# A change to a kernel

A Trainium2 kernel in Tile. Each change is traced through the code before it is run; then its result is given, and at the end why.

## The inputs

From the reference program:

~~~python
D_MODEL = 1024
BATCH = 1
SEQ = 128
DEPTH = 1
DEC_BATCH = 1
DEC_SEQ = 1024
PAST_LEN = 128
GRID_W = 64
D_INNER = 2 * D_MODEL
D_SSD = D_INNER // 2
D_CM = D_INNER - D_SSD
SSD_HEAD_DIM = 64
N_SSD_HEADS = D_SSD // SSD_HEAD_DIM
N_SSD_GROUPS = 4
D_STATE = 128
D_CONV = 5
SSD_CHUNK = 128
CM_CHUNK = 128
N_CM_HEADS = 8
CM_HEAD_DIM = D_CM // N_CM_HEADS
D_FF = 4 * D_MODEL
N_MOD = 6
EPS = 1e-6
D_XBC = D_SSD + 2 * N_SSD_GROUPS * D_STATE
D_IN_PROJ = D_SSD + D_XBC + 2 * N_SSD_HEADS + 2 * D_CM
SPLITS = (D_SSD, D_SSD + D_XBC, D_SSD + D_XBC + 2 * N_SSD_HEADS, D_SSD + D_XBC + 2 * N_SSD_HEADS + D_CM)
kernel_name = "hybrid_ssd_chunkmlp_diffusion_step"
_first_inputs = setup_inputs
_narrow_inputs = setup_inputs
~~~

The reference program's inputs, by name, type and shape:

~~~text
x_prompt: float32 [1, 128, 1024]
x_sample: float32 [1, 1024, 1024]
state_ssd: float32 [1, 1, 2, 16, 64, 128]
c: float32 [1, 1024]
c_ctx: float32 [1024]
w_ada: float32 [1, 1024, 6144]
b_ada: float32 [1, 6144]
norm1_g: float32 [1, 1024]
w_in: float32 [1, 1024, 5152]
conv_w: float32 [1, 5, 2048]
conv_b: float32 [1, 2048]
dt_bias: float32 [1, 2, 16]
A_log: float32 [1, 2, 16]
d_skip: float32 [1, 16]
ssd_norm_g: float32 [1, 1024]
cm_ln_g: float32 [1, 1024]
cm_ln_b: float32 [1, 1024]
cm_w_s: float32 [1, 8, 128, 128]
cm_b_s: float32 [1, 8, 128]
w_out: float32 [1, 2048, 1024]
norm2_g: float32 [1, 1024]
w_ff1: float32 [1, 1024, 4096]
w_ff2: float32 [1, 4096, 1024]
final_norm_g: float32 [1024]
~~~

## The kernel

This version passes the check below. Parts that the changes do not touch are left out, as marked.

~~~python
from contextlib import ExitStack
import concourse.bass as bass
import concourse.tile as tile
from concourse import mybir
from concourse.masks import make_identity
from concourse._compat import with_exitstack
F32 = mybir.dt.float32
F32R = mybir.dt.float32r
AF = mybir.ActivationFunctionType
ALU = mybir.AluOpType
AX = mybir.AxisListType
P = 128
D = 1024
KD = 8
TP = 128
TS = 1024
T = TP + TS
NT = T // P
SL = 384
NS = T // SL
NH = 16
EPS = 1e-6
DFF = 4096
NV = 352
FB = 2
NEG = -1.0e9
_COLS = [("b_ada", 48), ("norm1_g", 8), ("norm2_g", 8), ("ssd_norm_g", 8), ("final_norm_g", 8), ("conv_b", 16),
         ("cm_ln_g", 8), ("cm_ln_b", 8), ("c", 8), ("c_ctx", 8), ("d_skip", 8), ("conv_w", 80)]
NCOL = sum(n for _, n in _COLS)
N_PM = 4
LAG_CONV = 4
Y_WEIGH = 3
Y_ST1 = 1
Y_ST2 = 2
Y_FWD = 1
Y_CHUNK = 2
Y_ADA = 3
AT_ADA = 27
AT_ROW = 8
FIRST = 7
LAG_MIX = 8
LAG_DECAY = 8
AT_N = (9, 14)
M_W2 = 4
AT_C = (1, 4)
AHEAD = 1
LO_DVE = "z"
MATS_AT = (0, 4, 8)
U_AT = (0, 2, 5, 7, 8)
TB = 288
NQ = T // (2 * TB)
NB = DFF // P // 4 - 1
SLOT = ((0, 3), (1, 2))
BANK = {1: 0, 2: 0, 7: 1, 4: 1, 5: 2, 3: 2, 6: 3}
W_OF = {1: 6, 2: 0, 4: 1, 5: 2, 6: 3, 7: 4, 3: 5}
H_OF = {1: 0, 2: 1, 3: 2, 5: 3, 6: 4, 7: 5, 4: 6}
RAW = ((0,1), (1,0), (0, 1))
W0 = (((0, 2),), ((2, 3), (3, 4)), ((4, 6),), ((6, 8),))
KG = ((0, 3), (3, 6), (6, 8))
def cut(c0, c1):
    if c0 < TP < c1:
        return [(c0, TP, 0), (TP, c1, 1)]
    return [(c0, c1, int(c0 >= TP))]
def parts(s):
    return cut(s * SL, (s + 1) * SL)
def scols(s):
    return slice(s * SL, (s + 1) * SL)
def cc(c):
    return slice(c * P + 4, c * P + 4 + P) if c else slice(0, P)
@with_exitstack
def hybrid_layer(ctx, tc, i, y_out, st_out):
    nc = tc.nc
    PS = bass.MemoryType.PSUM
    PE = mybir.EngineType.PE
    cst = ctx.enter_context(tc.tile_pool(name="cst", bufs=1))
    dr = ctx.enter_context(tc.tile_pool(name="dr", bufs=1, space=bass.MemoryType.DRAM))
    held = ExitStack()
    wp = held.enter_context(tc.tile_pool(name="wp", bufs=2, reuse_waits="tile"))
    hp = held.enter_context(tc.tile_pool(name="hp", bufs=6, reuse_waits="tile"))
    pm = held.enter_context(tc.tile_pool(name="pm", bufs=N_PM, space=PS, reuse_waits="tile"))
    pq = held.enter_context(tc.tile_pool(name="pq", bufs=1, space=PS, reuse_waits="tile"))
    stack = ExitStack()
    pools = {}
    def phase(side="left", **sizes):
        nonlocal stack
        stack.close()
        stack = ExitStack()
        for nm in list(pools):
            if nm not in ("x1", "sq"):
                del pools[nm]
        for nm, n in sizes.items():
            pools[nm] = stack.enter_context(tc.tile_pool(name=nm, bufs=n, side=side, reuse_waits="tile"))
    def tl(tag, name, shape, dtype=F32):
        return pools[tag].tile([P] + list(shape), dtype, tag=tag, name=name)
    def big(name, shape, dtype=F32):
        return tl("b", name, shape, dtype)
    def med(name, shape=(SL,)):
        return tl("m", name, shape)
    def hpair(name):
        return tuple(hp.tile([P, KD, SL], F32R, tag="h", name=f"{name}{x}") for x in "hl")
    def mps(name="acc", w=SL):
        return pm.tile([P, 512], F32, tag="acc", name=name)[:, :w]
    def bank(tag, name, shape):
        return pq.tile([P] + list(shape), F32, tag=tag, name=name, bufs={"tp": 2, "S": 1, "y": 5 - N_PM}[tag])
    xT_d = dr.tile([NS, P, KD, SL], F32, name="xT_d")
    mix_d = dr.tile([P, KD, T], F32, name="mix_d")
    xc_d = [dr.tile([P, T], F32, name=f"xc_d{k}") for k in range(KD)]
    y_d = [dr.tile([P, 2, T], F32, name=f"y_d{g}") for g in range(4)]
    yz_d = [dr.tile([P, T], F32, name=f"yz_d{k}") for k in range(KD)]
    ycm_d = [dr.tile([P, T], F32, name=f"ycm_d{k}") for k in range(KD)]
    sq_d = dr.tile([P, T], F32, name="sq_d")
    arow_d = dr.tile([NT, 32, P], F32, name="arow_d")
    x1_d = dr.tile([P, KD, T], F32, name="x1_d")
    hid_d = [dr.tile([NQ, 7, P, 2, 2, TB], F32, name=f"hid_d{n}") for n in range(NB)]
    end_d = [dr.tile([2, P, T], F32, name=f"end_d{n}") for n in range(4)]
    vec = cst.tile([P, NCOL], F32, name="vec")
    nc.sync.dma_start(vec, i["vec"])
    eps_t = cst.tile([P, 1], F32, name="eps_t")
    nc.vector.memset(eps_t, EPS)
    ones = cst.tile([P, P], F32, name="ones")
    nc.vector.memset(ones, 1.0)
    ident = cst.tile([P, P], F32, name="ident")
    make_identity(nc, ident)
    off = {}
    r0 = 0
    for nm, n in _COLS:
        off[nm] = (r0, n)
        r0 += n
    def vcols(nm):
        return vec[:, off[nm][0]:off[nm][0] + off[nm][1]]
    def vcol(nm, k):
        return vec[:, off[nm][0] + k:off[nm][0] + k + 1]
    modT = cst.tile([P, 48, 2], F32, name="modT")
    gain1 = cst.tile([P, KD, 2], F32, name="gain1")
    gain2 = cst.tile([P, KD, 2], F32, name="gain2")
    g_half = cst.tile([P, KD], F32, name="g_half")
    dtr, lcol, wst, atot = (cst.tile([P, NT, 32], F32, name=nm) for nm in ("dtr", "lcol", "wst", "atot"))
    def split(hi, lo, src, lo_eng):
        nc.scalar.copy(hi, src)
        lo_eng.tensor_tensor(out=lo, in0=src, in1=hi.bitcast(F32), op=ALU.subtract)
    def wtile(src, name, tag="w", lo_eng=None):
        if tag == "w":
            raw = wp.tile([P, KD, P], F32, tag="raw", name=name + "r", bufs=2)
            hi, lo = (wp.tile([P, KD, P], F32R, tag="w", name=name + x, bufs=4) for x in "hl")
        else:
            raw = tl(tag + "r", name + "r", (KD, P))
            hi, lo = (tl(tag, name + x, (KD, P), F32R) for x in "hl")
        nc.sync.dma_start(raw, src)
        split(hi, lo, raw, lo_eng or nc.gpsimd)
        return hi, lo
    def product(ps, w, act, beside=None):
        wh, wl = w
        ah, al = act
        n = 0
        for k in range(KD):
            for a, b in ((wh, ah), (wh, al), (wl, ah)):
                nc.tensor.matmul(ps, a[:, k, :], b[:, k, :], start=n == 0, stop=n == 3 * KD - 1)
                n += 1
                if beside and n % KD == 0:
                    beside()
    def rms_factor(reds, name):
        w = reds[0].shape[-1]
        ps = mps(name + "p", w)
        for n, r in enumerate(reds):
            nc.tensor.matmul(ps, ones, r, start=n == 0, stop=n == len(reds) - 1)
        rs = med(name + "s", (w,))
        nc.scalar.activation(rs, ps, AF.Sqrt, bias=eps_t, scale=1.0 / D)
        nc.vector.reciprocal(rs, rs)
        return rs
    def modulate(xk, s, gain, sh0, hs, rs, ks=range(KD)):
        c0 = s * SL
        for a, b, v in parts(s):
            r = slice(a - c0, b - c0)
            for k in ks:
                o = med("hn")[:, :b - a]
                nc.vector.scalar_tensor_tensor(out=o, in0=xk[k][:, r], scalar=gain[:, k, v:v + 1], in1=rs[:, r],
                                               op0=ALU.mult, op1=ALU.mult)
                nc.scalar.activation(hs[0][:, k, r], o, AF.Identity, bias=modT[:, sh0 + k, v:v + 1])
                nc.vector.scalar_tensor_tensor(out=hs[1][:, k, r], in0=o, scalar=modT[:, sh0 + k, v:v + 1],
                                               in1=hs[0][:, k, r].bitcast(F32), op0=ALU.add, op1=ALU.subtract)
    phase(b=14, vg=4, m=4, xm=2, wa=2, ws=2, tab=1, cond=1, am=1)
    tab = tl("tab", "tab", (320,))
    nc.sync.dma_start(tab, i["sincos"])
    cw = cst.tile([P, 80], F32, name="cw")
    nc.vector.tensor_scalar(out=cw, in0=vcols("conv_w"), scalar1=0.5, scalar2=None, op0=ALU.mult)
    cbh = cst.tile([P, 16], F32, name="cbh")
# ... lines 187 to 190 left out
    for v, nm in ((0, "c_ctx"), (1, "c")):
        th = cst.tile([P, KD], F32, name=f"th{v}")
        nc.scalar.activation(th, vcols(nm), AF.Tanh, scale=0.5)
# ... lines 194 to 197 left out
        ps = bank("y", "adaps", (256,))
# ... lines 199 to 222 left out
    def ada(r):
        ps = bank("S", "adaps", (512,))
        for k in range(KD):
            for j2 in range(2):
                wa = tl("wa", "wa", (D,)) if j2 else wp.tile([P, D], F32, tag="raw", name="wa", bufs=2)
# ... lines 228 to 234 left out
        am = wp.tile([P, 512], F32, tag="raw", name="am", bufs=2)
# ... lines 236 to 241 left out
        for v in range(2):
            nc.vector.tensor_tensor(
                out=modT[:, 16 * r:16 * r + 16, v].rearrange("p (j q) -> p j q", q=4),
                in0=tq.rearrange("p q (j e) -> p j q e", e=32)[:, :, :, v],
                in1=vcols("b_ada")[:, 16 * r:16 * r + 16].rearrange("p (j q) -> p j q", q=4), op=ALU.add)
    def mkgain(g, sc0, nm):
        for v in range(2):
            nc.vector.scalar_tensor_tensor(out=g[:, :, v], in0=modT[:, sc0:sc0 + 8, v], scalar=1.0,
                                           in1=vcols(nm), op0=ALU.add, op1=ALU.mult)
    def place(x, k, s, eng):
        for a, b, v in parts(s):
            if v == 0:
                continue
            o = x[:, a - s * SL:b - s * SL].rearrange("p (r c) -> p r c", c=64)
            r0, r1 = (a - TP) // 64, (b - TP) // 64
            if k < 4:
                pos = tab[:, k * 16 + r0:k * 16 + r1].unsqueeze(2).to_broadcast([P, r1 - r0, 64])
            else:
                pos = tab[:, 64 * (k - 3):64 * (k - 2)].unsqueeze(1).to_broadcast([P, r1 - r0, 64])
            eng.tensor_tensor(out=o, in0=o, in1=pos, op=ALU.add)
    def square(x, acc):
        sq = med("sq")
        nc.scalar.activation(sq, x, AF.Square)
        if acc is not None:
            nc.vector.tensor_tensor(out=sq, in0=sq, in1=acc, op=ALU.add)
        return sq
    def first_norm(s):
        acc = None
        if s < 2:
            x = hp.tile([P, KD, SL], F32, tag="h", name=f"x{s}")
# ... lines 272 to 290 left out
    xk, acc = first_norm(0)
    rs = rms_factor([acc], "n")
    wv = []
    def wv_tiles(n):
        for a, b in KG:
            if n == 0 and a < 6:
                wv.append([wp.tile([P, 3, NV], F32R, tag="w", name="wv" + x, bufs=4) for x in "hl"])
            else:
                wv.append([big("wv" + x, (3, NV), F32R) for x in "hl"])
    def load_wv(n, pieces, eng=nc.gpsimd):
        for a, b in pieces:
            wh, wl = wv[3 * n + a // 3]
            r = slice(a % 3, a % 3 + b - a)
            raw = tl("wa", "vraw", (3, NV)) if RAW[n][a % len(RAW[n])] else wp.tile([P, 3, NV], F32, tag="raw", name="vraw", bufs=2)
            raw = raw[:, :b - a, :]
            d = nc.sync.dma_start(raw, i["w_v"][n, :, a:b, :])
            split(wh[:, r, :], wl[:, r, :], raw, eng)
        return d.ins
    region = ExitStack()
    region.enter_context(tc.manual_schedule(engines={PE}))
# ... lines 311 to 313 left out
    def spawn(gen, delay, kind=0):
        work.append([clock[0] + delay, gen, kind])
# ... lines 316 to 328 left out
    def wait_for(key):
        while key not in done:
            yield -1
    def v_products(n, k, js, pss, s):
        for j, ps in zip(js, pss):
            tt = slice(j * P, (j + 1) * P)
            a, b = h[s][0][:, k, tt], h[s][1][:, k, tt]
            wh, wl = (x[:, k % 3, :] for x in wv[3 * n + k // 3])
            for e, (x, w) in enumerate(((a, wh), (a, wl), (b, wh))):
                nc.tensor.matmul(ps[:, :NV], x, w, start=k == e == 0, stop=k == KD - 1 and e == 2)
            clock[1] += 3
            if clock[1] >= KD:
                clock[1] -= KD
                tick()
    early_ps = [[mps("vps") for _ in range(3)], [bank("S", "vps", (NV,)), bank("tp", "vps", (NV,)), mps("vps")]]
    row = cst.tile([P, 64 + NH], F32, name="row")
    todo = [(n, k) for q in range(0, KD, 2) for n in range(2) for k in (q, q + 1)]
    t = 0
    for q in range(4):
        for _ in first_ada(q):
# ... lines 349 to 362 left out
        x1 = first_norm(1)
# ... lines 364 to 370 left out
    def row_sums():
        for q in range(2):
            ps = bank("tp", "rps", (4, P))
            nc.tensor.matmul(ps, ones, wsT[:, 4 * q:4 * q + 4, :], start=True, stop=True)
            for j in range(4):
                k = 4 * q + j
                nc.vector.scalar_tensor_tensor(out=bsb[:, k, :], in0=ps[:, j, :], scalar=vcol("cm_ln_b", k),
                                               in1=bsb[:, k, :], op0=ALU.mult, op1=ALU.add)
            yield 3
    def x_stores():
        for s, x in ((0, xk), (1, x1[0])):
            for k in range(KD):
                nc.sync.dma_start(xT_d[s, :, k, :], x[k])
    def next_norm(s, xk, acc):
        rs = rms_factor([acc], "n")
        modulate(xk, s, gain1, 0, h[s], rs)
        yield 1
    def later_ada():
        yield from ada(1)
        yield from ada(2)
        mkgain(gain2, 32, "norm2_g")
    def mix(s, vgs):
        mv = wp.tile([P, 3, 2], F32, tag="mv", name="mv")
        for j in range(3):
            st6 = wp.tile([P, 2, 6], F32, tag="st6", name="st6")
# ... lines 396 to 398 left out
        rstd = wp.tile([P, 3], F32, tag="rstd", name="rstd")
# ... lines 400 to 420 left out
        A, t0, t1, t2 = (x.rearrange("p c h -> p (c h)") for x in (dtr, wst, atot, lcol))
# ... lines 422 to 445 left out
        def dirs(t, d):
            return t.rearrange("p c (g d e) -> p (c g) d e", d=2, e=4)[:, :, d, :]
# ... lines 448 to 452 left out
        ps = bank("y", "tps", (NT, 32))
        nc.tensor.matmul(ps, ones, atot, start=True, stop=True)
# ... lines 455 to 461 left out
        for c0 in range(0, NT, 3):
# ... lines 463 to 503 left out
    first = []
# ... lines 505 to 509 left out
    phase(xtm=1, mask=1, st=6, M=3, xw=1, xs=6, hf=2, yo=2, cb=1, H=2, B=2, cv=4, xp=2, m=2)
# ... lines 511 to 518 left out
    def conv(kind, g, m, xp):
        acc = tl("cv", "cv", (1156,))
# ... lines 521 to 528 left out
        G = groups[g]
# ... lines 530 to 535 left out
        else:
# ... lines 537 to 539 left out
            if m % 2:
                spawn(scan(g, G), LAG_CONV + 1, 1)
    def totm(src, put, gap):
        for c0 in range(0, NT, 4):
            n = min(4, NT - c0)
            ps = bank("tp", "tmp", (4, P))
            for c in range(n):
                nc.tensor.transpose(ps[:, c, :], src[:, cc(c0 + c)], ident)
            put(c0, c0 + n, ps[:, :n, :])
            yield gap
    def b_tail(G, g):
        if g:
            yield from wait_for(("states", g - 1))
        G.Bh, G.Bl = (tl("B", "B" + x, (NT, P), F32R) for x in "hl")
        def put(a, b, ps):
            nc.scalar.copy(G.Bh[:, a:b, :], ps)
            nc.vector.tensor_tensor(out=G.Bl[:, a:b, :], in0=ps, in1=G.Bh[:, a:b, :].bitcast(F32), op=ALU.subtract)
        yield from totm(G.BT, put, 1)
    def c_tail(G, g):
        if g:
            yield from wait_for(("scan", g - 1))
        G.cb = tl("cb", "cb", (NT, P))
        for c0 in range(0, NT, 4):
            n = min(4, NT - c0)
            ps = bank("tp", "cbp", (4, P))
            for c in range(n):
                nc.tensor.matmul(ps[:, c, :], G.BT[:, cc(c0 + c)], G.CT[:, cc(c0 + c)], start=True, stop=True)
            nc.scalar.copy(G.cb[:, c0:c0 + n, :], ps[:, :n, :])
            yield 1
    def x_tail(G, g, e, src):
        if g:
            yield from wait_for(("scan", g - 1))
        if G.xtm is None:
            G.xtm = tl("xtm", "xtm", (NT, 256))
        def put(a, b, ps):
            nc.scalar.copy(G.xtm[:, a:b, e * P:(e + 1) * P], ps)
        yield from totm(src, put, 1)
        G.n_x += 1
        if G.n_x == 2:
            done.add(("x", g))
    def heads(t):
        return t.rearrange("p (h q) -> p h q", q=64)
    def scan(g, G):
        def wcol(t, c, d):
            a = 8 * g + 4 * d
            return t[:, c, a:a + 4].unsqueeze(2).to_broadcast([P, 4, 64])
        yield from wait_for(("x", g))
        Ht = [tl("H", "H", (4, 256)) for _ in range(2)]
        Hb = [Ht[c // 4][:, c % 4, :] for c in range(8)]
# ... lines 589 to 591 left out
        def weigh(c, d):
            xw = tl("xw", "xw", (256,))
            nc.vector.tensor_tensor(out=heads(xw), in0=heads(G.xtm[:, c, :]), in1=wcol(wst, c, d), op=ALU.mult)
            xh, xl = (tl("xs", "xw" + x, (256,), F32R) for x in "hl")
            split(xh, xl, xw, nc.vector)
            return xh, xl
        def state(c, w, ps):
            xh, xl = w
            for n, (a, b) in enumerate(((G.Bh, xh), (G.Bh, xl), (G.Bl, xh))):
                nc.tensor.matmul(ps, a[:, c, :], b, start=n == 0, stop=n == 2)
        def decay(d, c, a, b):
            nc.gpsimd.tensor_tensor(out=heads(b), in0=heads(a), in1=wcol(atot, c, d), op=ALU.mult)
        def mats(c):
# ... lines 605 to 615 left out
            M = tl("M", "M", (4, P))
# ... lines 617 to 619 left out
        todo = [(0, 0), (0, 1)] + [(c, 1) for c in range(8, 1, -1)]
        todo += [(c, 0) for c in range(1, 8)]
        ws = [weigh(*todo[n]) for n in range(AHEAD)]
        def weighed(n):
            if n + AHEAD < len(todo):
                ws.append(weigh(*todo[n + AHEAD]))
            return ws[n]
        decay(1, 8, Hb[7], Hb[6])
        yield Y_WEIGH
        ps = None
# ... lines 630 to 687 left out
    for n, (kind, g, m) in enumerate(stream):
# ... lines 689 to 691 left out
        if kind in "BCx":
            xp = tl("xp", "xp", (1160,))
            nc.gpsimd.memset(xp[:, 0:2], 0.0)
            nc.gpsimd.memset(xp[:, 130:134], 0.0)
            nc.gpsimd.memset(xp[:, 1158:1160], 0.0)
        elif kind == "u":
            mxt = tl("xp", "mxt", (T,))
            nc.sync.dma_start(mxt, mix_d[:, g, :])
        else:
            while ("scan", max(g // 2, 2)) not in done:
                tick()
            yt = tl("xp", "yt", (T,))
# ... lines 704 to 706 left out
            nc.vector.scalar_tensor_tensor(out=yt, in0=xt, scalar=vcol("d_skip", g), in1=yt, op0=ALU.mult, op1=ALU.add)
            if sqa is None:
                sqa = tl("cv", "sqa", (T,))
        for s in range(NS):
            cs = scols(s)
            if n:
                ps = mps("ips")
                product(ps, w, h[s], tick)
            else:
                ps = first[s]
            if kind in "BCx":
                for a, b, v in parts(s):
                    o = a + 2 if v == 0 else a + 6
                    nc.scalar.copy(xp[:, o:o + b - a], ps[:, a - s * SL:b - s * SL])
            elif kind == "u":
                gu = med("gu")
                nc.scalar.activation(gu, ps, AF.Gelu_apprx_tanh)
                nc.vector.tensor_tensor(out=mxt[:, cs], in0=mxt[:, cs], in1=gu, op=ALU.mult)
            else:
                th = med("th")
                nc.scalar.activation(th, ps, AF.Tanh, scale=0.5)
                nc.vector.scalar_tensor_tensor(out=th, in0=th, scalar=1.0, in1=ps, op0=ALU.add, op1=ALU.mult)
                nc.vector.tensor_tensor(out=yt[:, cs], in0=yt[:, cs], in1=th, op=ALU.mult)
                sq = sqa[:, cs] if g == 0 else med("sq4")
                nc.scalar.activation(sq, yt[:, cs], AF.Square)
                if g:
                    nc.gpsimd.tensor_tensor(out=sqa[:, cs], in0=sqa[:, cs], in1=sq, op=ALU.add)
        if kind in "BCx":
            spawn(conv(kind, g, m, xp), 0, 2)
        elif kind == "u":
            nc.sync.dma_start(ycm_d[g], mxt)
        else:
            nc.sync.dma_start(yz_d[g], yt)
    nc.sync.dma_start(sq_d, sqa)
    region.close()
    stack.close()
    pools.clear()
    pools["sq"] = held.enter_context(tc.tile_pool(name="sq", bufs=2, reuse_waits="tile"))
    pools["x1"] = held.enter_context(tc.tile_pool(name="x1", bufs=1, reuse_waits="tile"))
    phase(a0=2, m=5, rsy=1, w2=4, w2r=2)
    x1t = tl("x1", "x1", (KD, T))
    x1 = [x1t[:, k, :] for k in range(KD)]
    for k in range(KD):
        nc.sync.dma_start(x1[k].rearrange("p (s t) -> p s t", t=SL), xT_d[:, :, k, :].rearrange("s p t -> p s t"))
    def add_scaled(ps, m, cols, g0):
        for a, b, v in cut(cols.start, cols.stop):
            nc.vector.scalar_tensor_tensor(out=x1[m][:, a:b], in0=ps[:, a - cols.start:b - cols.start],
                                           scalar=modT[:, g0 + m, v:v + 1], in1=x1[m][:, a:b], op0=ALU.mult, op1=ALU.add)
    def out_product(half, m, slices, acts, w):
        for s in slices:
            ps = mps("ops")
            product(ps, w, acts[s])
            add_scaled(ps, m, scols(s), 16)
            if half == 0:
                sumsq(s, xs1[s][m])
    def cm_acts(s, pair):
        ah, al = pair
        for k in range(KD):
            ld = med("ld")
            nc.sync.dma_start(ld, ycm_d[k][:, scols(s)])
            split(ah[:, k, :], al[:, k, :], ld, nc.vector)
        return pair
    def ssd_acts(s, pair):
        ah, al = pair
        for k in range(KD):
            ld = med("ld")
            nc.sync.dma_start(ld, yz_d[k][:, scols(s)])
            nc.gpsimd.tensor_tensor(out=ld, in0=ld, in1=rs_y[:, scols(s)], op=ALU.mult)
            nc.scalar.activation(ah[:, k, :], ld, AF.Copy, scale=g_half[:, k:k + 1])
            nc.vector.scalar_tensor_tensor(out=al[:, k, :], in0=ld, scalar=g_half[:, k:k + 1], in1=ah[:, k, :].bitcast(F32),
                                           op0=ALU.mult, op1=ALU.subtract)
        return pair
    def a0pair(name):
        return tuple(tl("a0", name + x, (KD, SL), F32R) for x in "hl")
    acts = [cm_acts(0, a0pair("c0"))]
    rs_y = tl("rsy", "rs_y", (T,))
    for s0, slices in enumerate(((0,), (1, 2))):
        for m in range(KD):
            out_product(1, m, slices, acts, wtile(i["w_out"][1, m], "wo", "w2" if m % 2 and (s0 or m > M_W2) else "w", nc.vector if m % 2 else nc.gpsimd))
            if s0 == 0 and m in AT_C:
                acts.append(cm_acts(len(acts), hpair(f"c{len(acts)}")))
                if len(acts) == NS:
                    nc.sync.dma_start(rs_y, sq_d)
            if 0 in slices and m >= KD - NS:
                s = m - KD + NS
                r = rs_y[:, scols(s)]
                ps = mps("rps")
                nc.tensor.matmul(ps, ones, r, start=True, stop=True)
                nc.scalar.activation(r, ps, AF.Sqrt, bias=eps_t, scale=0.25 / D)
                nc.vector.reciprocal(r, r)
    xs1 = [[x1[k][:, scols(s)] for k in range(KD)] for s in range(NS)]
    sums = {}
    def sumsq(key, x, eng=nc.vector):
        if key not in sums:
            sums[key] = tl("sq", "red", (x.shape[-1],))
            nc.scalar.activation(sums[key], x, AF.Square)
        else:
            sq = med("sq", (x.shape[-1],))
            nc.scalar.activation(sq, x, AF.Square)
            eng.tensor_tensor(out=sums[key], in0=sums[key], in1=sq, op=ALU.add)
    h2 = []
    def norm2(s):
        rs = rms_factor([sums[s]], "n")
        h2.append(hpair(f"h2{s}"))
        modulate(xs1[s], s, gain2, 24, h2[s], rs)
        nc.sync.dma_start(x1_d[:, :, scols(s)], x1t[:, :, scols(s)])
    acts = [ssd_acts(0, hpair("y0")), ssd_acts(1, a0pair("y1")), ssd_acts(2, hpair("y2"))]
    for s in range(NS):
        for m in range(KD):
            out_product(0, m, (s,), acts, wtile(i["w_out"][0, m], "wo", "w2" if m % 2 else "w"))
            if s and m == 0:
                norm2(s - 1)
    phase("right", r=4, rh=2, m=4)
    def ff1(f, put, after=None):
        w = wtile(i["w_ff1"][f], "w1")
        for s in range(NS):
            ps = mps("fps")
            product(ps, w, h2[s])
            put(s, ps)
            if after and s == 1:
                after()
    def to_blocks(e, R):
        def put(s, ps):
            for t in range(2 * NQ):
                a, b = max(t * TB, s * SL), min((t + 1) * TB, (s + 1) * SL)
                if a < b:
                    nc.scalar.activation(R[t // 2][:, SLOT[e][t % 2], a - t * TB:b - t * TB], ps[:, a - s * SL:b - s * SL], AF.Relu)
        return put
    def combine(R, n, q):
        b11, b21, b22, t1, t2, t3, t4 = (R[:, j, :] for j in range(7))
        nc.scalar.activation(R[:, 0:4, :], R[:, 0:4, :], AF.Square)
        for o, x, y, op in ((t3, b22, t1, ALU.subtract), (t1, t1, b11, ALU.subtract), (t2, t3, b11, ALU.add), (t4, b21, t2, ALU.subtract)):
            nc.gpsimd.tensor_tensor(out=o, in0=x, in1=y, op=op)
        rh = tl("rh", "rh", (7, TB), F32R)
        split(rh, R.bitcast(F32R), R, nc.vector)
        for z, x in enumerate((rh.bitcast(F32), R)):
            nc.sync.dma_start(hid_d[n // 2][q, :, :, n % 2, z, :].rearrange("j p t -> p j t"), x)
    for n in range(2 * NB):
        R = [tl("r", "r", (7, TB)) for _ in range(NQ)]
        for e in range(2):
            ff1(2 * n + e, to_blocks(e, R), (lambda: norm2(NS - 1)) if n == e == 0 else None)
        for q in range(NQ):
            combine(R[q], n, q)
    for n in range(4):
        fa, fh = tl("r", "fa", (T,)), tl("rh", "fh", (T,), F32R)
        ff1(4 * NB + n, lambda s, ps: nc.scalar.activation(fa[:, scols(s)], ps, AF.Relu))
        nc.scalar.activation(fa, fa, AF.Square)
        split(fh, fa.bitcast(F32R), fa, nc.vector)
        nc.sync.dma_start(end_d[n][0], fh.bitcast(F32))
        nc.sync.dma_start(end_d[n][1], fa)
    stack.close()
    held.close()
    pools.clear()
    pf = ctx.enter_context(tc.tile_pool(name="pf", bufs=2, space=PS, reuse_waits="tile"))
    phase(acc=8, wr1=2, wf1=1, x=1, fin=6, wf0=1, wr0=2, hid=17)
    acc = [[tl("acc", "acc", (7, TB)) for _ in range(NQ)] for _ in range(4)]
    def w2_blocks(kb, m):
        F = tl(f"wf{m % 2}", "wf", (2, 8, P))
        for e in range(2):
            for f, o in ((0, 6), (1, 0)):
                nc.sync.dma_start(F[:, e, o:o + 2, :], i["w_ff2"][4 * kb + 2 * e + f][:, 2 * m:2 * m + 2, :])
        a12, a22, s1, s2, s3, s4, a11, a21 = (F[:, :, j, :] for j in range(8))
        for o, x, y, op in ((s3, a11, a21, ALU.subtract), (s1, a21, a22, ALU.add), (s2, s1, a11, ALU.subtract), (s4, a12, s2, ALU.subtract)):
            nc.gpsimd.tensor_tensor(out=o, in0=x, in1=y, op=op)
        wh, wl = (tl(f"wr{m % 2}", "w2" + x, (2, 7, P), F32R) for x in "hl")
        for e in range(2):
            split(wh[:, e], wl[:, e], F[:, e, 0:7, :], nc.vector)
        return wh, wl
    def hidden(kb, q, js):
        out = {}
        for j in js:
            out[j] = tl("hid", "hid", (2, 2, TB), F32R)
            nc.sync.dma_start(out[j].bitcast(F32), hid_d[kb][q, H_OF[j]])
        return out
    def products(ps, js, w, h, first):
        for j in js:
            n = 0
            for e in range(2):
                for wz, hz in ((0, 0), (0, 1), (1, 0)):
                    nc.tensor.matmul(ps[:, BANK[j], :TB], w[wz][:, e, W_OF[j], :], h[j][:, e, hz, :], start=first and n == 0, stop=n == 5,
                                     skip_group_check=True)
                    n += 1
    def evict(o, ps, fresh):
        if fresh:
            nc.scalar.copy(o, ps)
        else:
            nc.vector.tensor_tensor(out=o, in0=o, in1=ps, op=ALU.add)
    SOLE, MORE = (1, 7, 5, 6), (2, 4, 3)
    def slot(m, t):
        return acc[m // 2][t // 2][:, ((4, 6), (5, 1))[m % 2][t % 2], :]
    def assemble(m, q):
        A = acc[m][q]
        x = tl("x", "x", (4, TB))
        nc.sync.dma_start(x.rearrange("p (e t) c -> p e (t c)", t=2), x1_d[:, 2 * m:2 * m + 2, 2 * q * TB:2 * (q + 1) * TB])
        nc.gpsimd.tensor_tensor(out=A[:, 0], in0=A[:, 0], in1=A[:, 3], op=ALU.add)
        nc.gpsimd.tensor_tensor(out=A[:, 1], in0=A[:, 1], in1=A[:, 2], op=ALU.add)
        nc.vector.tensor_tensor(out=A[:, 5:7], in0=A[:, 5:7], in1=A[:, 0:1].to_broadcast([P, 2, TB]), op=ALU.add)
        nc.vector.tensor_tensor(out=A[:, 1], in0=A[:, 1], in1=A[:, 0], op=ALU.add)
        for e in range(2):
            for t in range(2):
                o = slot(2 * m + e, 2 * q + t)
                for a, b, v in cut((2 * q + t) * TB, (2 * q + t + 1) * TB):
                    r = slice(a - (2 * q + t) * TB, b - (2 * q + t) * TB)
                    nc.vector.scalar_tensor_tensor(out=o[:, r], in0=o[:, r], scalar=modT[:, 40 + 2 * m + e, v:v + 1],
                                                   in1=x[:, 2 * e + t, r], op0=ALU.mult, op1=ALU.add)
    for kb in range(NB):
        hs = [{} for _ in range(NQ)]
        for js in (SOLE, MORE):
            for q in range(NQ):
                hs[q].update(hidden(kb, q, js))
        for m in range(4):
            w = w2_blocks(kb, m)
            pss = [pf.tile([P, 4, 512], F32, tag="u", name="ups") for _ in range(NQ)]
            for q in range(NQ):
                products(pss[q], SOLE, w, hs[q], True)
                evict(acc[m][q][:, 0:4, :], pss[q][:, 0:4, :TB], kb == 0)
            for q in range(NQ):
                products(pss[q], MORE, w, hs[q], False)
                evict(acc[m][q][:, 4:7, :], pss[q][:, 0:3, :TB], kb == 0)
            if kb == NB - 1:
                assemble(m, 0)
    ws, fs = [], []
    for n in range(4):
        fs.append([tl("hid", "f" + x, (T,), F32R) for x in "hl"])
        for z in range(2):
            nc.sync.dma_start(fs[n][z].bitcast(F32), end_d[n][z])
        raw = tl(f"wf{n % 2}", "wl", (KD, P))
        nc.sync.dma_start(raw, i["w_ff2"][4 * NB + n])
        ws.append([tl("hid", "w" + x, (KD, P), F32R) for x in "hl"])
        split(*ws[n], raw, nc.vector)
    early = (0, 2, 4)
    def final(t, c0, c1, reds):
        cols = slice(c0, c1)
        ps = pf.tile([P, 4, 512], F32, tag="u", name="nps")[:, 0, :c1 - c0]
        for n, r in enumerate(reds):
            nc.tensor.matmul(ps, ones, r[:, cols], start=n == 0, stop=n == len(reds) - 1)
        rs = tl("fin", "rs", (c1 - c0,))
        nc.scalar.activation(rs, ps, AF.Sqrt, bias=eps_t, scale=1.0 / D)
        nc.vector.reciprocal(rs, rs)
        for m in range(KD):
            x = slot(m, t)[:, cols]
            if m not in early:
                nc.vector.scalar_tensor_tensor(out=x, in0=x, scalar=vcol("final_norm_g", m), in1=rs, op0=ALU.mult, op1=ALU.mult)
            else:
                nc.gpsimd.tensor_tensor(out=x, in0=x, in1=rs, op=ALU.mult)
            nc.sync.dma_start(y_out[m, :, t * TB + c0:t * TB + c1], x)
    behind = None
    for t in range(2 * NQ):
        red = tl("fin", "red", (TB,))
        for m in range(KD):
            if m % 4 == 0:
                pst = pf.tile([P, 4, 512], F32, tag="u", name="lps")
            ps = pst[:, m % 4, :TB]
            n = 0
            for (wh, wl), (fh, fl) in zip(ws, fs):
                for a, x in ((wh, fh), (wh, fl), (wl, fh)):
                    nc.tensor.matmul(ps, a[:, m, :], x[:, t * TB:(t + 1) * TB], start=n == 0, stop=n == 11)
                    n += 1
            o = slot(m, t)
            for a, b, v in cut(t * TB, (t + 1) * TB):
                r = slice(a - t * TB, b - t * TB)
                nc.vector.scalar_tensor_tensor(out=o[:, r], in0=ps[:, r], scalar=modT[:, 40 + m, v:v + 1], in1=o[:, r],
                                               op0=ALU.mult, op1=ALU.add)
            sq = red if m == 0 else tl("fin", "sq", (TB,))
            nc.scalar.activation(sq, o, AF.Square)
            if 0 < m < KD - 1 or (m and t < 2 * NQ - 1):
                nc.gpsimd.tensor_tensor(out=red, in0=red, in1=sq, op=ALU.add)
            if m in early:
                nc.scalar.activation(o, o, AF.Copy, scale=vcol("final_norm_g", m))
            if t == 0 and m % 2 == 0:
                assemble(m // 2, 1)
            if m == 1 and t:
                final(t - 1, 0, TB, [behind])
        behind = red
    for c in range(0, TB, TB // 2):
        final(2 * NQ - 1, c, c + TB // 2, [red, sq])
    stack.close()
def _positions():
    import numpy as np
    nf = D // 4
    omega = (np.float32(1.0) / (np.float32(10000.0) ** (np.arange(nf, dtype=np.float32) / np.float32(nf)))).astype(np.float32)
    ar = np.arange(16, dtype=np.float32)[:, None] * omega
    ac = np.arange(64, dtype=np.float32)[:, None] * omega
    a = np.concatenate([np.sin(ar), np.cos(ar)], 1).astype(np.float32).T.reshape(4, P, 16)
    b = np.concatenate([np.sin(ac), np.cos(ac)], 1).astype(np.float32).T.reshape(4, P, 64)
    return np.concatenate([a.transpose(1, 0, 2).reshape(P, 64), b.transpose(1, 0, 2).reshape(P, 256)], 1)
def _layout(x):
    import numpy as np
    def fcol(a):
        return a.reshape(-1, P).T
    def wcols(w, cols):
        w = w[:, cols].reshape(KD, P, -1, P)
        return w.transpose(2, 1, 0, 3)
    def gde(a):
        return a.reshape(a.shape[:-1] + (2, 4, 4)).swapaxes(-3, -2).reshape(a.shape)
    w = {k: v[0] for k, v in x.items() if k not in ("c_ctx", "final_norm_g")}
    tok = np.concatenate([x["x_prompt"][0], x["x_sample"][0]], 0)
    vecs = {nm: fcol(x[nm] if nm in ("c_ctx", "final_norm_g") else w[nm].reshape(-1)) for nm, _ in _COLS if nm != "d_skip"}
    vecs["d_skip"] = fcol(np.repeat(w["d_skip"], 64))
    win = w["w_in"]
    wv = np.concatenate([gde(win[:, 3072:3104]), win[:, 4128:5152]], 1)
    order = np.concatenate([np.arange(1024, 3072), np.arange(3104, 4128), np.arange(0, 1024)])
    return {
        "xT": tok.reshape(NS, SL, KD, P).transpose(0, 3, 2, 1),
        "vec": np.concatenate([vecs[nm] for nm, _ in _COLS], 1),
        "rows": np.concatenate([gde(w["dt_bias"].reshape(-1)), gde(w["A_log"].reshape(-1)), w["d_skip"]])[None],
        "cm_b_s": w["cm_b_s"][None],
        "w_s": w["cm_w_s"].transpose(2, 0, 1),
        "state": w["state_ssd"][0].reshape(2, 4, 256, P).transpose(1, 3, 0, 2),
# ... lines 1016 to 1018 left out
        "w_in": wcols(win, order),
        "w_out": np.stack([wcols(w["w_out"][:D], slice(None)), wcols(w["w_out"][D:], slice(None))]),
        "w_ff1": wcols(w["w_ff1"], slice(None)),
        "w_ff2": w["w_ff2"].reshape(DFF // P, P, KD, P),
        "sincos": _positions(),
    }
_OUTS = [("y", (KD, P, T)), ("state", (4, P, 512))]
def kernel(**inputs):
# ... lines 1027 to 1033 left out
    for name, a in _layout({k: _np.asarray(v) for k, v in inputs.items()}).items():
        a = _np.ascontiguousarray(a)
        arrays[f"in_{name}_dram"] = a
        args[name] = nc.dram_tensor(f"in_{name}_dram", a.shape, _mybir.dt.from_np(a.dtype), kind="ExternalInput").ap()
    outs = [nc.dram_tensor(f"out_{nm}_dram", shape, F32, kind="ExternalOutput").ap() for nm, shape in _OUTS]
# ... lines 1039 to 1046 left out
~~~

## The check

Each version is built for the chip and then run in the instruction-level simulator with its race detector on. The run must end, and the outputs must be finite and agree with the reference within bounds. A version can fail by a data race, a semaphore race, a deadlock, NaN or inf, wrong values, a read of memory that it has not written, or a refusal by the build. The simulator fills memory that was never written with NaN and refuses most reads of bytes that still belong to an earlier tile. Tile gives a tile its slot at its first write; tiles of one tag take their slots in the order in which the code first writes them, while other ready work may be reordered; a deadlock over slots is found when the kernel is built.

## Change 1, to the kernel above

~~~diff
--- before.py
+++ after.py
@@ -51,7 +51,7 @@
 NQ = T // (2 * TB)
 NB = DFF // P // 4 - 1
 SLOT = ((0, 3), (1, 2))
-BANK = {1: 0, 2: 0, 7: 1, 4: 1, 5: 2, 3: 2, 6: 3}
+BANK = {6: 0, 1: 1, 2: 1, 5: 2, 3: 2, 7: 3, 4: 3}
 W_OF = {1: 6, 2: 0, 4: 1, 5: 2, 6: 3, 7: 4, 3: 5}
 H_OF = {1: 0, 2: 1, 3: 2, 5: 3, 6: 4, 7: 5, 4: 6}
 RAW = ((0,1), (1,0), (0, 1))
@@ -86,7 +86,7 @@
         stack.close()
         stack = ExitStack()
         for nm in list(pools):
-            if nm not in ("x1", "sq"):
+            if nm not in ("x1", "sq", "hid1"):
                 del pools[nm]
         for nm, n in sizes.items():
             pools[nm] = stack.enter_context(tc.tile_pool(name=nm, bufs=n, side=side, reuse_waits="tile"))
@@ -112,7 +112,7 @@
     arow_d = dr.tile([NT, 32, P], F32, name="arow_d")
     x1_d = dr.tile([P, KD, T], F32, name="x1_d")
     hid_d = [dr.tile([NQ, 7, P, 2, 2, TB], F32, name=f"hid_d{n}") for n in range(NB)]
-    end_d = [dr.tile([2, P, T], F32, name=f"end_d{n}") for n in range(4)]
+    end_d = [[dr.tile([P, 2, 2, TB], F32, name=f"end_d{t}{n}") for n in range(2)] for t in range(2 * NQ)]
     vec = cst.tile([P, NCOL], F32, name="vec")
     nc.sync.dma_start(vec, i["vec"])
     eps_t = cst.tile([P, 1], F32, name="eps_t")
@@ -742,10 +742,9 @@
     stack.close()
     pools.clear()
     pools["sq"] = held.enter_context(tc.tile_pool(name="sq", bufs=2, reuse_waits="tile"))
-    pools["x1"] = held.enter_context(tc.tile_pool(name="x1", bufs=1, reuse_waits="tile"))
+    pools["x1"] = ctx.enter_context(tc.tile_pool(name="x1", bufs=KD, side="right", reuse_waits="tile"))
     phase(a0=2, m=5, rsy=1, w2=4, w2r=2)
-    x1t = tl("x1", "x1", (KD, T))
-    x1 = [x1t[:, k, :] for k in range(KD)]
+    x1 = [tl("x1", "x1", (T,)) for k in range(KD)]
     for k in range(KD):
         nc.sync.dma_start(x1[k].rearrange("p (s t) -> p s t", t=SL), xT_d[:, :, k, :].rearrange("s p t -> p s t"))
     def add_scaled(ps, m, cols, g0):
@@ -809,14 +808,17 @@
         rs = rms_factor([sums[s]], "n")
         h2.append(hpair(f"h2{s}"))
         modulate(xs1[s], s, gain2, 24, h2[s], rs)
-        nc.sync.dma_start(x1_d[:, :, scols(s)], x1t[:, :, scols(s)])
+        for k in range(KD):
+            nc.sync.dma_start(x1_d[:, k, scols(s)], x1[k][:, scols(s)])
     acts = [ssd_acts(0, hpair("y0")), ssd_acts(1, a0pair("y1")), ssd_acts(2, hpair("y2"))]
     for s in range(NS):
         for m in range(KD):
             out_product(0, m, (s,), acts, wtile(i["w_out"][0, m], "wo", "w2" if m % 2 else "w"))
             if s and m == 0:
                 norm2(s - 1)
-    phase("right", r=4, rh=2, m=4)
+    phase(rh=2, m=6)
+    first = ExitStack()
+    pools["r"] = first.enter_context(tc.tile_pool(name="r", bufs=4, side="right", reuse_waits="tile"))
     def ff1(f, put, after=None):
         w = wtile(i["w_ff1"][f], "w1")
         for s in range(NS):
@@ -847,43 +849,77 @@
             ff1(2 * n + e, to_blocks(e, R), (lambda: norm2(NS - 1)) if n == e == 0 else None)
         for q in range(NQ):
             combine(R[q], n, q)
+    first.close()
+    pools["hid1"] = ctx.enter_context(tc.tile_pool(name="hid1", bufs=7, side="right", reuse_waits="tile"))
+    ring = iter(["x1"] * 8 + ["hid1"] * 7 + ["hid2"] * 3 + (["x1"] * 8 + ["hid1"] * 7 + ["hid2"] * 3) * 8)
+    def ringed(name, shape, dtype=F32R):
+        return tl(next(ring), name, shape, dtype)
+    def w2_load(kb, m, place):
+        for e in range(2):
+            for f, o in ((0, 6), (1, 0)):
+                nc.sync.dma_start(place[e][:, o:o + 2, :], i["w_ff2"][4 * kb + 2 * e + f][:, 2 * m:2 * m + 2, :])
+    def w2_combine(F):
+        a12, a22, s1, s2, s3, s4, a11, a21 = (F[..., j, :] for j in range(8))
+        for o, x, y, op in ((s3, a11, a21, ALU.subtract), (s1, a21, a22, ALU.add), (s2, s1, a11, ALU.subtract), (s4, a12, s2, ALU.subtract)):
+            nc.gpsimd.tensor_tensor(out=o, in0=x, in1=y, op=op)
+    def hidden(kb, q, js):
+        out = {}
+        for j in js:
+            out[j] = ringed("hid", (2, 2, TB))
+            nc.sync.dma_start(out[j].bitcast(F32), hid_d[kb][q, H_OF[j]])
+        return out
+    SOLE, MORE = (1, 7, 5, 6), (2, 4, 3)
+    ORDER = [(js, q) for js in (SOLE, MORE) for q in range(NQ)]
+    def first_operands():
+        F = [ringed("wf", (8, P), F32) for e in range(2)]
+        w2_load(0, 0, F)
+        hs = [{} for _ in range(NQ)]
+        for js, q in ORDER[:2]:
+            hs[q].update(hidden(0, q, js))
+        hs[0].update(hidden(0, 0, MORE[:1]))
+        w = [[None, None], [None, None]]
+        for e in range(2):
+            w2_combine(F[e])
+            w[0][e], w[1][e] = (ringed("w2" + x, (7, P)) for x in "hl")
+            split(w[0][e], w[1][e], F[e][:, 0:7, :], nc.vector)
+        return w, hs
     for n in range(4):
-        fa, fh = tl("r", "fa", (T,)), tl("rh", "fh", (T,), F32R)
-        ff1(4 * NB + n, lambda s, ps: nc.scalar.activation(fa[:, scols(s)], ps, AF.Relu))
-        nc.scalar.activation(fa, fa, AF.Square)
-        split(fh, fa.bitcast(F32R), fa, nc.vector)
-        nc.sync.dma_start(end_d[n][0], fh.bitcast(F32))
-        nc.sync.dma_start(end_d[n][1], fa)
+        def put(s, ps):
+            fa, fh = med("fa"), tl("m", "fh", (SL,), F32R)
+            nc.scalar.activation(fa, ps, AF.Relu)
+            nc.scalar.activation(fa, fa, AF.Square)
+            split(fh, fa.bitcast(F32R), fa, nc.vector)
+            for z, x in enumerate((fh.bitcast(F32), fa)):
+                for t in range(2 * NQ):
+                    a, b = max(t * TB, s * SL), min((t + 1) * TB, (s + 1) * SL)
+                    if a < b:
+                        nc.sync.dma_start(end_d[t][n // 2][:, n % 2, z, a - t * TB:b - t * TB], x[:, a - s * SL:b - s * SL])
+        ff1(4 * NB + n, put)
+        if n == 0:
+            w_first, h_first = first_operands()
     stack.close()
     held.close()
-    pools.clear()
-    pf = ctx.enter_context(tc.tile_pool(name="pf", bufs=2, space=PS, reuse_waits="tile"))
-    phase(acc=8, wr1=2, wf1=1, x=1, fin=6, wf0=1, wr0=2, hid=17)
+    for nm in list(pools):
+        if nm not in ("x1", "hid1"):
+            del pools[nm]
+    banks = ExitStack()
+    pf = banks.enter_context(tc.tile_pool(name="pf", bufs=2, space=PS, reuse_waits="tile"))
+    phase(wf1=1, wr1=2, x=1, fin=6, hid2=3, wf0=1, wr0=2, acc=8)
     acc = [[tl("acc", "acc", (7, TB)) for _ in range(NQ)] for _ in range(4)]
     def w2_blocks(kb, m):
         F = tl(f"wf{m % 2}", "wf", (2, 8, P))
-        for e in range(2):
-            for f, o in ((0, 6), (1, 0)):
-                nc.sync.dma_start(F[:, e, o:o + 2, :], i["w_ff2"][4 * kb + 2 * e + f][:, 2 * m:2 * m + 2, :])
-        a12, a22, s1, s2, s3, s4, a11, a21 = (F[:, :, j, :] for j in range(8))
-        for o, x, y, op in ((s3, a11, a21, ALU.subtract), (s1, a21, a22, ALU.add), (s2, s1, a11, ALU.subtract), (s4, a12, s2, ALU.subtract)):
-            nc.gpsimd.tensor_tensor(out=o, in0=x, in1=y, op=op)
+        w2_load(kb, m, (F[:, 0], F[:, 1]))
+        w2_combine(F)
         wh, wl = (tl(f"wr{m % 2}", "w2" + x, (2, 7, P), F32R) for x in "hl")
         for e in range(2):
             split(wh[:, e], wl[:, e], F[:, e, 0:7, :], nc.vector)
-        return wh, wl
-    def hidden(kb, q, js):
-        out = {}
-        for j in js:
-            out[j] = tl("hid", "hid", (2, 2, TB), F32R)
-            nc.sync.dma_start(out[j].bitcast(F32), hid_d[kb][q, H_OF[j]])
-        return out
+        return [[wh[:, 0], wh[:, 1]], [wl[:, 0], wl[:, 1]]]
     def products(ps, js, w, h, first):
         for j in js:
             n = 0
             for e in range(2):
                 for wz, hz in ((0, 0), (0, 1), (1, 0)):
-                    nc.tensor.matmul(ps[:, BANK[j], :TB], w[wz][:, e, W_OF[j], :], h[j][:, e, hz, :], start=first and n == 0, stop=n == 5,
+                    nc.tensor.matmul(ps[:, BANK[j], :TB], w[wz][e][:, W_OF[j], :], h[j][:, e, hz, :], start=first and n == 0, stop=n == 5,
                                      skip_group_check=True)
                     n += 1
     def evict(o, ps, fresh):
@@ -891,53 +927,71 @@
             nc.scalar.copy(o, ps)
         else:
             nc.vector.tensor_tensor(out=o, in0=o, in1=ps, op=ALU.add)
-    SOLE, MORE = (1, 7, 5, 6), (2, 4, 3)
     def slot(m, t):
-        return acc[m // 2][t // 2][:, ((4, 6), (5, 1))[m % 2][t % 2], :]
-    def assemble(m, q):
+        return acc[m // 2][t // 2][:, ((4, 5), (6, 3))[m % 2][t % 2], :]
+    def assemble(m, q, eng):
         A = acc[m][q]
         x = tl("x", "x", (4, TB))
-        nc.sync.dma_start(x.rearrange("p (e t) c -> p e (t c)", t=2), x1_d[:, 2 * m:2 * m + 2, 2 * q * TB:2 * (q + 1) * TB])
-        nc.gpsimd.tensor_tensor(out=A[:, 0], in0=A[:, 0], in1=A[:, 3], op=ALU.add)
-        nc.gpsimd.tensor_tensor(out=A[:, 1], in0=A[:, 1], in1=A[:, 2], op=ALU.add)
+        c = 2 * q * TB
+        nc.sync.dma_start(x[:, 1:3, :], x1_d[:, 2 * m, c:c + 2 * TB].rearrange("p (t c) -> p t c", t=2))
+        nc.sync.dma_start(x[:, 3, :], x1_d[:, 2 * m + 1, c:c + TB])
+        nc.sync.dma_start(x[:, 0, :], x1_d[:, 2 * m + 1, c + TB:c + 2 * TB])
+        nc.gpsimd.tensor_tensor(out=A[:, 0], in0=A[:, 0], in1=A[:, 1], op=ALU.add)
+        nc.gpsimd.tensor_tensor(out=A[:, 3], in0=A[:, 3], in1=A[:, 2], op=ALU.add)
+        yield
         nc.vector.tensor_tensor(out=A[:, 5:7], in0=A[:, 5:7], in1=A[:, 0:1].to_broadcast([P, 2, TB]), op=ALU.add)
-        nc.vector.tensor_tensor(out=A[:, 1], in0=A[:, 1], in1=A[:, 0], op=ALU.add)
+        nc.vector.tensor_tensor(out=A[:, 3], in0=A[:, 3], in1=A[:, 0], op=ALU.add)
         for e in range(2):
             for t in range(2):
-                o = slot(2 * m + e, 2 * q + t)
-                for a, b, v in cut((2 * q + t) * TB, (2 * q + t + 1) * TB):
-                    r = slice(a - (2 * q + t) * TB, b - (2 * q + t) * TB)
-                    nc.vector.scalar_tensor_tensor(out=o[:, r], in0=o[:, r], scalar=modT[:, 40 + 2 * m + e, v:v + 1],
-                                                   in1=x[:, 2 * e + t, r], op0=ALU.mult, op1=ALU.add)
+                o, t0 = slot(2 * m + e, 2 * q + t), (2 * q + t) * TB
+                for a, b, v in cut(t0, t0 + TB):
+                    r = slice(a - t0, b - t0)
+                    nc.scalar.activation(o[:, r], o[:, r], AF.Copy, scale=modT[:, 40 + 2 * m + e, v:v + 1])
+        eng.tensor_tensor(out=A[:, 3:7], in0=A[:, 3:7], in1=x, op=ALU.add)
+        yield
+    todo = []
+    def put_together(*units):
+        while todo:
+            next(todo.pop())
+        for m, q, eng in units:
+            g = assemble(m, q, eng)
+            next(g)
+            todo.insert(0, g)
     for kb in range(NB):
-        hs = [{} for _ in range(NQ)]
-        for js in (SOLE, MORE):
-            for q in range(NQ):
-                hs[q].update(hidden(kb, q, js))
+        hs = h_first if kb == 0 else [{} for _ in range(NQ)]
+        for js, q in ORDER:
+            js = [j for j in js if j not in hs[q]]
+            hs[q].update(hidden(kb, q, js))
         for m in range(4):
-            w = w2_blocks(kb, m)
+            w = w_first if kb == m == 0 else w2_blocks(kb, m)
             pss = [pf.tile([P, 4, 512], F32, tag="u", name="ups") for _ in range(NQ)]
-            for q in range(NQ):
-                products(pss[q], SOLE, w, hs[q], True)
-                evict(acc[m][q][:, 0:4, :], pss[q][:, 0:4, :TB], kb == 0)
-            for q in range(NQ):
-                products(pss[q], MORE, w, hs[q], False)
-                evict(acc[m][q][:, 4:7, :], pss[q][:, 0:3, :TB], kb == 0)
+            for js, q in ORDER:
+                products(pss[q], js, w, hs[q], js is SOLE)
+                evict(*((acc[m][q][:, 0:4, :], pss[q][:, 0:4, :TB]) if js is SOLE else (acc[m][q][:, 4:7, :], pss[q][:, 1:4, :TB])), kb == 0)
             if kb == NB - 1:
-                assemble(m, 0)
-    ws, fs = [], []
+                put_together((m, 0, nc.gpsimd))
+    put_together()
+    banks.close()
+    pl = ctx.enter_context(tc.tile_pool(name="pl", bufs=6, space=PS, reuse_waits="tile"))
+    pn = ctx.enter_context(tc.tile_pool(name="pn", bufs=2, space=PS, reuse_waits="tile"))
+    ws, fs = [], [[None, None] for t in range(2 * NQ)]
+    def f_load(t, n):
+        fs[t][n] = ringed("f", (2, 2, TB))
+        nc.sync.dma_start(fs[t][n].bitcast(F32), end_d[t][n])
     for n in range(4):
-        fs.append([tl("hid", "f" + x, (T,), F32R) for x in "hl"])
-        for z in range(2):
-            nc.sync.dma_start(fs[n][z].bitcast(F32), end_d[n][z])
         raw = tl(f"wf{n % 2}", "wl", (KD, P))
         nc.sync.dma_start(raw, i["w_ff2"][4 * NB + n])
-        ws.append([tl("hid", "w" + x, (KD, P), F32R) for x in "hl"])
+        ws.append([ringed("w" + x, (KD, P)) for x in "hl"])
         split(*ws[n], raw, nc.vector)
+        if n % 2:
+            f_load(0, n // 2)
+    for t in range(1, 2 * NQ):
+        for n in range(2):
+            f_load(t, n)
     early = (0, 2, 4)
     def final(t, c0, c1, reds):
         cols = slice(c0, c1)
-        ps = pf.tile([P, 4, 512], F32, tag="u", name="nps")[:, 0, :c1 - c0]
+        ps = pn.tile([P, 512], F32, tag="n", name="nps")[:, :c1 - c0]
         for n, r in enumerate(reds):
             nc.tensor.matmul(ps, ones, r[:, cols], start=n == 0, stop=n == len(reds) - 1)
         rs = tl("fin", "rs", (c1 - c0,))
@@ -954,14 +1008,12 @@
     for t in range(2 * NQ):
         red = tl("fin", "red", (TB,))
         for m in range(KD):
-            if m % 4 == 0:
-                pst = pf.tile([P, 4, 512], F32, tag="u", name="lps")
-            ps = pst[:, m % 4, :TB]
-            n = 0
-            for (wh, wl), (fh, fl) in zip(ws, fs):
-                for a, x in ((wh, fh), (wh, fl), (wl, fh)):
-                    nc.tensor.matmul(ps, a[:, m, :], x[:, t * TB:(t + 1) * TB], start=n == 0, stop=n == 11)
-                    n += 1
+            ps = pl.tile([P, 512], F32, tag="l", name="lps")[:, :TB]
+            k = 0
+            for n, (wh, wl) in enumerate(ws):
+                for a, z in ((wh, 0), (wh, 1), (wl, 0)):
+                    nc.tensor.matmul(ps, a[:, m, :], fs[t][n // 2][:, n % 2, z, :], start=k == 0, stop=k == 11)
+                    k += 1
             o = slot(m, t)
             for a, b, v in cut(t * TB, (t + 1) * TB):
                 r = slice(a - t * TB, b - t * TB)
@@ -973,9 +1025,11 @@
                 nc.gpsimd.tensor_tensor(out=red, in0=red, in1=sq, op=ALU.add)
             if m in early:
                 nc.scalar.activation(o, o, AF.Copy, scale=vcol("final_norm_g", m))
-            if t == 0 and m % 2 == 0:
-                assemble(m // 2, 1)
-            if m == 1 and t:
+            if t < 2 and m in (2, 6):
+                put_together((2 * t + m // 4, 1, nc.vector))
+            if t < 3 and m in (4, 7):
+                put_together()
+            if m == 3 and t:
                 final(t - 1, 0, TB, [behind])
         behind = red
     for c in range(0, TB, TB // 2):
~~~

### Trace

1. The hunks, in order.
 - `BANK`: product 6 in bank 0, products 1 and 2 in bank 1, 5 and 3 in bank 2, 7 and 4 in bank 3.
 - `phase`: keeps `"hid1"` in `pools`.
 - `end_d`: four `[2, P, T]` tiles become 4x2 tiles `[P, 2, 2, TB]`.
 - `x1`: one tile becomes 8 tiles of 4608 B, right side, owned by `ctx`; `norm2` stores per k.
 - Pools `rh=2, m=6` on the left, `r=4` on the right in `first`, then `hid1` (7) on the right.
 - `ring`: tags x1, hid1, hid2 in runs of 8, 7, 3. `first_operands` prefetches inside the end loop.
 - Last phase: `hid2=3` replaces `hid=17`; PSUM `pf` goes in `banks`, then `pl` (6) and `pn` (2).
 - `slot`, `assemble` (now a generator), `put_together`, `f_load`, per-block `ps`, `final` at m 3.

2. Does the new bank map still give the right block sums? `SOLE` starts banks 1, 3, 2, 0, one product each. The first evict gives A0=P6, A1=P1, A2=P5, A3=P7. `MORE` has `start` false and adds to banks 1, 3, 2. The second evict takes `pss[q][:, 1:4, :TB]`: A4=P1+P2, A5=P5+P3, A6=P7+P4. By the Trainium skill's page on PSUM, a matmul without the first flag adds where the written bit is set. Each bank holds one product's columns 0 to 287 with bits set, and no other start touches that bank in between.

3. Old assembly: A0=P1+P6=U, A1=P7+P5, outputs A4=P1+P2, A5=P7+P4+U, A6=P5+P3+U, A1=P7+P5+U, with slots `((4, 6), (5, 1))`. New: A0=P6+P1=U, A3=P7+P5, A5=P5+P3+U, A6=P7+P4+U, A3=P7+P5+U. The new slots `((4, 5), (6, 3))` name the same four quantities: even/odd token block for even m is 4 and 5, for odd m 6 and 3.

4. Does `x` line up with `A[:, 3:7]`? A3 is (2m+1, second block), and `x[:, 0, :]` loads `c + TB:c + 2 * TB` of row 2m+1. A4 and A5 take `x[:, 1:3, :]`, row 2m in both blocks. A6 takes `x[:, 3, :]`, row 2m+1 at c. All four match. The gate multiply is now an in-place Copy with a per-partition scale before the add, the same algebra. `cut(0, 288)` gives 0 to 128 and 128 to 288, so the whole block is scaled.

5. Is every generator advanced twice? At kb 6, m 0: `todo` is empty and unit (0,0) runs to its first yield. At m 1 it is finished and (1,0) starts. At m 3, (3,0) starts, and the bare `put_together()` finishes it. In the t loop, t 0 starts (0,1) at m 2, ends it at m 4, starts (1,1) at m 6 and ends it at m 7. For t 1 the units are (2,1) and (3,1), the latter ended at m 7. Slots with t 2 and 3 are first used at t 2. At t 2 the calls find `todo` empty. The `x` pool has one buffer, and each new x is written after the previous final add, so its slot frees.

6. Ring, with real counts. `first_operands`: F 2, hidden 4+4+1, weights 4, total 15, that is x1 eight and hid1 seven. So hid2 is not asked for before its pool exists. The first eight x1 requests need the residual tiles freed. Their last readers are `modulate` and the x1_d stores of `norm2(2)`, called at n 0, e 0, long before.

7. kb 0 then needs (4,3) for q 0 and (2,4,3) for q 1: hid2 three, x1 two. The x1 tags hold F[0], F[1] and six hidden tiles. F's last reader is the split in `first_operands`, so two slots free without waiting on kb 0. `js` is rebound inside the loop, yet `js is SOLE` is tested in a later loop over `ORDER`, which still holds the originals.

8. Middle trip: kb 1 starts at ring position 20 and takes 14 tiles, x1 six, hid1 seven, hid2 one. All kb 0 readers come earlier in code. Any 14 consecutive positions fit 8, 7 and 3. After kb 6 the position is 20+6*14=104, which is 14 modulo 18.

9. Last trip: hid1 one, hid2 three, x1 eight, hid1 four, total 16 for 8 weight and 8 f tiles. That makes five hid1 out of seven and eight x1 out of eight. None has to wait for another of the sixteen. The iterator has 162 entries and 120 are drawn. No slot cycle appears.

10. Who writes `end_d`? For s 0, t 0 covers 0 to 288 and t 1 covers 288 to 384; s 1 gives t 1 384 to 576 and t 2 576 to 768; s 2 gives t 2 768 to 864 and t 3 the rest. Each n writes half `n % 2` of tile `n // 2`, with z 0 high and z 1 the low part left in `fa` after `split`. The closure reads n while `ff1` runs in the same trip. Reads use `fs[t][n // 2][:, n % 2, z, :]` with z 0, 1, 0. No byte is unwritten.

11. `end_d` names such as `end_d01` are distinct, and each tile keeps its own DRAM. `x1_d` is written for all k in every `norm2`. `hid_d[0]` is complete before the prefetch.

12. First operands: `w[0][e]` holds (7, P) and is indexed `w[wz][e][:, W_OF[j], :]`; `w2_blocks` returns the same nesting. `F[..., j, :]` means [P,P] for the single tile and [P,2,P] for the pair. The gpsimd operands are all SBUF.

13. Pool nesting. Right: x1, r, r closed, hid1. Left: held pools, sq, phase; all closed before the last phase. Each side is last-in first-out, though held closes under the live x1; `side` is a per-pool argument, and no printed line makes the two sides one stack. PSUM: 8 banks of pm/pq, then 2x4, then 6+2; `banks.close()` precedes `pl`.

14. Space in the last phase. acc 64512, wr 2x14336, wf 2x8192, x 4608, fin 6912, hid2 13824 give 134912 on the left; x1 36864 and hid1 32256 on the right. Sum 204032, growth 4608 over the old 199424. The printed `cst` tiles come to about 7840 B, giving 211872 against about 212,800, a margin of about 1,000 B. Whether the left-out lines add `cst` tiles cannot be seen. The x1 phase is unchanged at 200704 plus `cst`. The rh/r/m phase is 102400+36864+57600=196864, smaller.

15. `fin` with `final` moved to m 3: live tiles are two reds, one square and one rs, four of six. `behind` is read before its slot is needed. The last `red` omits m 7 and `[red, sq]` supplies it. `pl` tiles are each evicted by the vector op that follows.

16. Weighing. No fault follows from the printed lines. The riskiest new access is the prefetch into x1 and hid1 slots; it closes by `norm2(NS - 1)` running at `n == e == 0` and by `first.close()` before `hid1`. What remains is the tight space sum and the two-sided pool order. The forecast is a pass.

Verdict before the run: it passes the check (chance of passing: 82 in 100).

### Result

The version passed the check. It also gave the right result on a Trainium2 chip.

## Why change 1 passed

A near version deadlocked:

~~~text
DeadlockException: Deadlock detected!
Tile hid_12653 (needed by I-12654, InstDMACopy from kernel.py::869) is waiting for a slot of tag 'x1' of pool 'x1' (bufs=8); all of that tag's slots are held by hid_12236, hid_12238, hid_12240, hid_12242, hid_12244, hid_12246, hid_12649, hid_12651.
Tile hid_13070 (needed by I-13071, InstDMACopy from kernel.py::869) is waiting for a slot of tag 'hid1' of pool 'hid1' (bufs=7); all of that tag's slots are held by hid_12248, hid_12250, hid_12252, w2h_12258, w2h_12266, w2l_12259, w2l_12267.
[cut]
~~~

From that version to this one:

~~~diff
--- before.py
+++ after.py
@@ -852,5 +852,5 @@
     first.close()
     pools["hid1"] = ctx.enter_context(tc.tile_pool(name="hid1", bufs=7, side="right", reuse_waits="tile"))
-    ring = iter(["x1"] * 8 + ["hid1"] * 7 + ["hid2"] * 2 + (["x1"] * 8 + ["hid1"] * 7 + ["hid2"] * 2) * 8)
+    ring = iter(["x1"] * 8 + ["hid1"] * 7 + ["hid2"] * 3 + (["x1"] * 8 + ["hid1"] * 7 + ["hid2"] * 3) * 8)
     def ringed(name, shape, dtype=F32R):
         return tl(next(ring), name, shape, dtype)
@@ -905,5 +905,5 @@
     banks = ExitStack()
     pf = banks.enter_context(tc.tile_pool(name="pf", bufs=2, space=PS, reuse_waits="tile"))
-    phase(wf1=1, wr1=2, x=1, fin=6, hid2=2, wf0=1, wr0=2, acc=8)
+    phase(wf1=1, wr1=2, x=1, fin=6, hid2=3, wf0=1, wr0=2, acc=8)
     acc = [[tl("acc", "acc", (7, TB)) for _ in range(NQ)] for _ in range(4)]
     def w2_blocks(kb, m):
~~~

The riskiest place is the slot count in `kb` 0. `first_operands` draws 15 tiles: two `F`, nine hidden and four weight tiles, filling x1 (8) and hid1 (7). The loop then needs five more hidden tiles. With `["hid2"] * 3` these take three hid2 slots and two x1 slots, the two that `F[0]` and `F[1]` free after their `split`. The first product round thus keeps 14 hidden and 4 weight tiles, 18 in 8 + 7 + 3 slots.

With hid2 at 2 there are 17 slots, and the ring sends three tiles to x1. The message matches: `hid_12653` waits on x1, held by six prefetched hidden tiles and by `hid_12649` and `hid_12651`. Those six are read again up to `m` 3. But the missing tile is product 3 of `q` 1. Without it no `m` can finish its `MORE` products for `q` 1, and the `pf` tile of that `q` stays taken. The `pf` tile of `q` 0 can be evicted, but with two `pf` slots the readers at `m` 3 are never reached. `hid_13070` waits on hid1, whose holders are three hidden and four weight tiles, the other seven from the prefetch.

The rule, from the check's text and the message: a tile waits for a slot of its own tag, and when all of that tag's slots are held by tiles whose last readers depend on the waiter, the cycle closes. The near version's deadlock is found in the build, so nothing reached a chip.

The trace in hindsight. The forecast was right. Steps 6 and 7 decided it: 15 draws, then "hid2 three, x1 two", with only the two `F` slots free without waiting on `kb` 0. The near version's message lists exactly those six old and two new x1 holders. Recounted and right: 14 draws per later `kb`, position 104, 120 of 162 entries and 204032 bytes; the margin is about 1,000. The result settles the doubts left open in steps 13 and 14, the two-sided pool order and the unseen `cst` tiles. Those two rested partly on builder behaviour or left-out lines.

To carry over. When operands are dealt over several tags in a fixed ring, count for the first round the tiles alive together per tag, prefetched weights included, and check that every slot reused within the round belongs to a tile whose last reader does not depend on that round.
